# A change to a kernel

A Trainium2 kernel in Tile. Each change is traced through the code before it is run; then its result is given, and at the end why.

## The inputs

From the reference program:

~~~python
D_MODEL = 1024
BATCH = 1
SEQ = 256
DEPTH = 1
D_MIX = D_MODEL
ATTN_HEADS = 8
HEAD_DIM = 64
D_ATTN = ATTN_HEADS * HEAD_DIM
CONV_GROUPS = 8
D_CONV = D_MIX - D_ATTN
CONV_WIDTH = 3
IDX_HEADS = 8
IDX_DIM = 64
MAX_TOPK = 256
Q_BLOCK = 128
PEER_HEADS = 8
PEER_KEYS = 128
PEER_EXPERTS = PEER_KEYS * PEER_KEYS
PEER_HALF = 128
PEER_QDIM = 2 * PEER_HALF
PEER_TOPK = 16
EPS = 1e-6
SPLITS = [D_ATTN, D_ATTN, D_ATTN, D_CONV, D_CONV, D_CONV, IDX_HEADS * IDX_DIM, IDX_DIM, IDX_HEADS]
D_IN = sum(SPLITS)
kernel_name = "hybrid_dsa_shortconv_peer_block"
_drawn_inputs = setup_inputs
def setup_inputs(seed: int = 0) -> dict:
    key = jax.random.key(seed)
    ks = jax.random.split(key, 20)
    f32 = jnp.float32
    nrm = lambda k, shape, s: jax.random.normal(k, shape, f32) * s
    return {
        "x": nrm(ks[0], (BATCH, SEQ, D_MODEL), 1.0),
        "c": nrm(ks[1], (BATCH, D_MODEL), 1.0),
        "norm1_w": 1.0 + nrm(ks[2], (D_MODEL,), 0.02),
        "norm2_w": 1.0 + nrm(ks[3], (D_MODEL,), 0.02),
        "w_ada": nrm(ks[4], (D_MODEL, 6 * D_MODEL), D_MODEL ** -0.5),
        "b_ada": nrm(ks[5], (6 * D_MODEL,), 0.02),
        "w_in": nrm(ks[6], (D_MODEL, D_IN), D_MODEL ** -0.5),
        "q_norm_w": 1.0 + nrm(ks[7], (HEAD_DIM,), 0.02),
        "k_norm_w": 1.0 + nrm(ks[8], (HEAD_DIM,), 0.02),
        "conv_w": nrm(ks[9], (CONV_WIDTH, D_CONV), CONV_WIDTH ** -0.5),
        "conv_b": nrm(ks[10], (D_CONV,), 0.01),
        "attn_out_norm_w": 1.0 + nrm(ks[11], (D_ATTN,), 0.02),
        "conv_out_norm_w": 1.0 + nrm(ks[12], (D_CONV,), 0.02),
        "w_out": nrm(ks[13], (D_MIX, D_MODEL), D_MIX ** -0.5),
        "peer_wq": nrm(ks[14], (D_MODEL, PEER_HEADS * PEER_QDIM), D_MODEL ** -0.5),
        "peer_subkeys": nrm(ks[15], (PEER_HEADS, 2, PEER_KEYS, PEER_HALF), PEER_HALF ** -0.5),
        "peer_u": nrm(ks[16], (PEER_EXPERTS, D_MODEL), D_MODEL ** -0.5),
        "peer_v": nrm(ks[17], (PEER_EXPERTS, D_MODEL), PEER_HEADS ** -0.5),
    }
def setup_inputs(seed=0):
    import zlib
    import numpy as np
    out = dict(_drawn_inputs(seed))
    spreads = {}
    factors = {'norm2_w': 10.736,
     'q_norm_w': 8.0,
     'k_norm_w': 8.0,
     'conv_b': 8.0,
     'attn_out_norm_w': 12.183,
     'conv_out_norm_w': 13.36}
    for name, (base, spread) in spreads.items():
        noise = np.random.default_rng([zlib.crc32(name.encode()), seed]).standard_normal(out[name].shape)
        drawn = base * np.exp(spread * noise) if base else spread * noise
        out[name] = __import__('jax').numpy.asarray(drawn.astype(out[name].dtype))
    for name, factor in factors.items():
        out[name] = (out[name] * factor).astype(out[name].dtype)
    return out
~~~

## The kernel

This version passes the check below. Parts that the changes do not touch are left out, as marked.

~~~python
from contextlib import ExitStack
import numpy as np
import concourse.bass as bass
import concourse.tile as tile
from concourse import mybir
F32 = mybir.dt.float32
F32R = mybir.dt.float32r
I32 = mybir.dt.int32
U32 = mybir.dt.uint32
AF = mybir.ActivationFunctionType
OP = mybir.AluOpType
AX = mybir.AxisListType
PSUM = bass.MemoryType.PSUM
D = 1024
L = 256
KD = D // 128
NT = L // 128
H = 8
HD = 64
EPS = 1e-6
NEG = -3.4028234663852886e38
HID = -1.0e30
IDX_TOPK = 64
IDX_SCALE = (64 ** -0.5) * (8 ** -0.5)
ATT_SCALE = HD ** -0.5
NJ = 128
PAIRS = [16 // (a + 1) for a in range(16)]
NC2 = sum(PAIRS)
GT = 4
AHEAD = 2
BUDGET = 1.4
J0 = 64
ADA_AFTER = {n: 1 for n in (1, 2, 3, 4, 6, 8, 10, 12, 14, 17, 18, 20, 21, 22, 24, 25, 26, 28,
                            29, 30, 31, 32, 33, 34)}
def layout(a):
# ... lines 36 to 42 left out
    cols = [b_ada[1], b_ada[0], a["norm1_w"], b_ada[4], b_ada[3], a["norm2_w"]]
# ... lines 44 to 47 left out
    iw = w[:, :, 3648:3656]
    def stat(z):
        n = z.shape[2] // 128
        return z.reshape(KD, 128, n, 128).transpose(2, 1, 0, 3)
# ... lines 52 to 58 left out
    o["qk_w"] = np.stack([np.tile(a["q_norm_w"], 2), np.tile(a["k_norm_w"], 2)], axis=1)
# ... lines 60 to 67 left out
def flat(ap):
    return ap.rearrange("p a b -> p (a b)")
def body(tc, i, out, dbg=None):
    nc = tc.nc
    ctx = ExitStack()
    def pool(name, bufs=1, **kw):
        return ctx.enter_context(tc.tile_pool(name=name, bufs=bufs, **kw))
    def dump(name, ap):
        if dbg is not None and name in dbg:
            nc.sync.dma_start(out=dbg[name], in_=ap)
# ... lines 78 to 82 left out
    p_mm = pool("p_mm", 2, space=PSUM)
    p_g = pool("p_g", 2, space=PSUM)
    raw_pools = [raws]
    turn = [0]
    def load(src):
        turn[0] += 1
        raw = raw_pools[turn[0] % len(raw_pools)].tile([128, D], F32, name="raw")
        nc.sync.dma_start(out=raw, in_=src)
        return raw
    def split(hi, lo, src):
        nc.scalar.copy(hi, src)
        nc.vector.tensor_tensor(lo, src, hi.bitcast(F32), op=OP.subtract)
    def mm3(ps, a, b, first, last):
        nc.tensor.matmul(ps, a[0], b[0], start=first, stop=False)
        nc.tensor.matmul(ps, a[0], b[1], start=False, stop=False)
        nc.tensor.matmul(ps, a[1], b[0], start=False, stop=last)
# ... lines 99 to 101 left out
    def pump(depth):
        while queue and len(loaded) < depth:
            src, use = queue.pop(0)
            loaded.append((load(src), use))
    def advance():
        pump(1)
        raw, use = loaded.pop(0)
        if use is not None:
            use(raw)
            return
        hi = his.tile([128, D], F32R, name="hi")
        lo = los.tile([128, D], F32R, name="lo")
        split(hi, lo, raw)
        ahead.append((hi, lo))
    def fill(n=AHEAD, depth=1):
        while (queue or loaded) and len(ahead) < n:
            pump(depth)
            advance()
        pump(depth)
    def take():
        fill(1)
        return ahead.pop(0)
    ct = keep.tile([128, KD], F32, name="ct")
    nc.sync.dma_start(out=ct, in_=i["ct"])
    ones = keep.tile([128, 128], F32, name="ones")
    nc.vector.memset(ones, 1.0)
    iota = keep.tile([128, 128], F32, name="iota")
    nc.gpsimd.iota(iota, pattern=[[1, 128]], base=0, channel_multiplier=0,
                   allow_small_or_imprecise_dtypes=True)
    ident = keep.tile([128, 128], F32, name="ident")
    nc.gpsimd.affine_select(out=ident, in_=ones, pattern=[[-1, 128]], compare_op=OP.is_equal,
                            fill=0.0, base=0, channel_multiplier=1)
    eps = keep.tile([128, 1], F32, name="eps")
    nc.vector.memset(eps, EPS)
    sc = keep.tile([128, KD], F32, name="sc")
    xs = keep.tile([128, NT, D], F32, name="xs")
    gate2 = keep.tile([128, D], F32, name="gate2")
    h2h = keep.tile([128, KD, L], F32R, name="h2h")
    h2l = keep.tile([128, KD, L], F32R, name="h2l")
    p1 = ExitStack()
    p1.enter_context(tc.manual_schedule())
    def pool1(name, bufs=1, **kw):
        return p1.enter_context(tc.tile_pool(name=name, bufs=bufs, **kw))
# ... lines 145 to 148 left out
    raw_pools.append(raws1)
    def rstd(dst, ssq, n):
        nc.scalar.activation(out=dst, in_=ssq, func=AF.Sqrt, scale=1.0 / n, bias=eps)
        nc.vector.reciprocal(dst, dst)
    first = [(m, k) for m in (1, 0) for k in range(KD)]
    held = {}
    def ada_load():
        if first:
            mk = first.pop(0)
            held[mk] = load(i["w_ada"][mk])
    ada_load()
    nc.scalar.activation(out=sc, in_=ct, func=AF.Silu)
    for tb in range(NT):
        nc.sync.dma_start(out=xs[:, tb], in_=i["x"][tb * 128:(tb + 1) * 128])
    for _ in range(4):
        ada_load()
    cols = a1.tile([128, 6, KD], F32, name="cols")
    nc.gpsimd.dma_start(out=cols, in_=i["cols"])
    gate1 = a1.tile([128, D], F32, name="gate1")
    nc.gpsimd.memset(gate1, 0.0)
    nc.gpsimd.dma_start(out=gate1[0:1], in_=i["b_gate"][0:1])
    nc.gpsimd.memset(gate2, 0.0)
    nc.gpsimd.dma_start(out=gate2[0:1], in_=i["b_gate"][1:2])
    qkw2 = a1.tile([128, 2], F32, name="qkw2")
    nc.gpsimd.dma_start(out=qkw2, in_=i["qk_w"])
    cw = a1.tile([128, 4, 5], F32, name="cw")
    nc.gpsimd.dma_start(out=cw, in_=i["conv"])
    aow = a1.tile([128, 512], F32, name="aow")
    nc.gpsimd.dma_start(out=aow, in_=i["aow"].broadcast_to([128, 512]))
    def ada_row(acc, k):
        def use(raw):
            nc.vector.scalar_tensor_tensor(acc, raw, sc[:, k:k + 1], acc, op0=OP.mult, op1=OP.add)
        return use
    def fold(col, acc, each=None):
        ps = p_g.tile([128, KD], F32, name="pg")
        for n in range(KD):
            nc.tensor.matmul(ps[:, n:n + 1], acc[:, n * 128:n * 128 + 128], ones[:, 0:1], start=True, stop=True)
        return lambda: nc.vector.tensor_tensor(col, ps, col, op=OP.add)
    def first_row(acc, k):
        def use(raw):
            nc.vector.tensor_scalar(acc, raw, sc[:, k:k + 1], None, op0=OP.mult)
        return use
    acc = [w1.tile([128, D], F32, name=f"acc{m}") for m in range(2)]
    def ada_use(acc, k):
        return (ada_row if k else first_row)(acc, k)
    def ada_scale(m):
        nc.vector.scalar_tensor_tensor(cols[:, m], cols[:, m], 1.0, cols[:, m + 2], op0=OP.add, op1=OP.mult)
    hb = [w1.tile([128, D], F32, name=f"hb{tb}") for tb in range(NT)]
    xr = a1.tile([128, NT], F32, name="xr")
    ss2 = a1.tile([128, NT, 2], F32, name="ss2")
    h1 = [a1.tile([128, KD, L], F32R, name=n) for n in ("h1h", "h1l")]
    e0 = ExitStack()
    hT = e0.enter_context(tc.tile_pool(name="a0", bufs=1)).tile([128, KD, L], F32, name="hT")
    def normed(tb):
        nc.vector.tensor_tensor(xr[:, tb:tb + 1], ss2[:, tb, 0:1], ss2[:, tb, 1:2], op=OP.add)
        rstd(xr[:, tb:tb + 1], xr[:, tb:tb + 1], D)
        for g in range(2):
            s = slice(g * 512, (g + 1) * 512)
            nc.vector.tensor_scalar(hb[tb][:, s], xs[:, tb, s], xr[:, tb:tb + 1], None, op0=OP.mult)
    def sumsq(tb, g):
        s = slice(g * 512, (g + 1) * 512)
        nc.scalar.activation(out=hb[tb][:, s], in_=xs[:, tb, s], func=AF.Square, accum_out=ss2[:, tb, g:g + 1])
    def transposed(tb, use=None):
        for g in range(2):
            pt = p_mm.tile([128, 4, 128], F32, name="mm")
            for k in range(4):
                c = (g * 4 + k) * 128
                nc.tensor.transpose(pt[:, k], hb[tb][:, c:c + 128], ident)
            if use is None:
                nc.scalar.copy(hT[:, g * 4:g * 4 + 4, tb * 128:tb * 128 + 128], pt)
            else:
                use(tb, g, pt)
    folds = []
    for n, (m, k) in enumerate([(m, k) for m in (1, 0) for k in range(KD)]):
        ada_use(acc[m], k)(held.pop((m, k)))
        ada_load()
        if k == KD - 1:
            folds.append(fold(cols[:, 1 - m], acc[m]))
        if n == 2:
            for tb in range(NT):
# ... lines 229 to 234 left out
    W = [(i["w_ik"][0].rearrange("p k c -> p (k c)"), None)]
    W += [(i["w_iq"][n].rearrange("p k c -> p (k c)"), None) for n in range(4)]
    W += [(i["w_kv"][0, u, kh].rearrange("p k c -> p (k c)"), None) for u in range(2) for kh in range(2)]
    W += [(i["w_q"][n].rearrange("p k c -> p (k c)"), None) for n in range(4)]
    W += [(i["w_kv"][1, u, kh].rearrange("p k c -> p (k c)"), None) for u in range(2) for kh in range(2)]
    W += [(i["w_c"][n, z].rearrange("p k c -> p (k c)"), None) for n in range(4) for z in range(3)]
    W += [(i["w_out"][n], None) for n in range(KD)]
    W += [(i["wq"][hp].rearrange("p k c -> p (k c)"), None) for hp in range(16)]
    W += [(i["pu"][j].rearrange("p k c -> p (k c)"), None) for j in range(NJ)]
    ada = [(i["w_ada"][2, k], ada_row(gate1, k)) for k in range(KD)]
    ada += [(i["w_ada"][m, k], ada_use(acc[m - 3], k)) for m in (4, 3) for k in range(KD)]
    for n, w in enumerate(W):
        queue.append(w)
        for _ in range(ADA_AFTER.get(n, 0)):
            queue.append(ada.pop(0))
    assert not ada
    for j in range(NJ):
        if j >= 16 and j % 8 == 0 and j < 80:
            k = (j - 16) // 8
            queue.append((i["w_ada"][5, k], ada_row(gate2, k)))
        queue.append((i["pv"][j], None))
    fill(2, 6)
    for f in folds:
        f()
    ada_scale(0)
    for k in range(KD):
        v = hT[:, k]
        if k % 2 == 0:
            nc.vector.tensor_scalar(v, v, cols[:, 0, k:k + 1], cols[:, 1, k:k + 1], op0=OP.mult, op1=OP.add)
        else:
            nc.scalar.activation(out=v, in_=v, func=AF.Identity, scale=cols[:, 0, k:k + 1],
                                 bias=cols[:, 1, k:k + 1])
        split(h1[0][:, k], h1[1][:, k], v)
    dump("h1h", h1[0].bitcast(F32))
    e0.close()
    wa = pool1("wa", 2)
    a2 = pool1("a2")
    iqT = a1.tile([128, 4, L], F32, name="iqT")
    ikT = a1.tile([128, L], F32, name="ikT")
    iwT = a1.tile([128, L], F32, name="iwT")
    iwt = a1.tile([128, NT, 8], F32, name="iwt")
    kn = a1.tile([128, NT, 512], F32, name="kn")
    vt = a1.tile([128, NT, 512], F32, name="vt")
    kT = a1.tile([128, 4, L], F32, name="kT")
    qT = a1.tile([128, 4, L], F32, name="qT")
    ssk = a1.tile([128, NT, H], F32, name="ssk")
    rk = a1.tile([128, NT, H], F32, name="rk")
    rq = a1.tile([128, NT, H], F32, name="rq")
    qkw = a1.tile([128, 1], F32, name="qkw")
    nc.vector.tensor_scalar(qkw, qkw2[:, 0:1], qkw2[:, 1:2], ATT_SCALE, op0=OP.mult, op1=OP.mult)
    blk = a1.tile([128, 2], F32, name="blk")
    nc.vector.memset(blk, 0.0)
    nc.vector.memset(blk[0:64, 0:1], 1.0)
    nc.vector.memset(blk[64:128, 1:2], 1.0)
    ymh = a1.tile([128, KD, L], F32R, name="ymh")
    yml = a1.tile([128, KD, L], F32R, name="yml")
    yc = a1.tile([128, 4, L], F32, name="yc")
    rc = a1.tile([128, L], F32, name="rc")
    SS = [128 * (tb + 1) for tb in range(NT)]
    TS = [slice(tb * 128, tb * 128 + 128) for tb in range(NT)]
    isc = [a1.tile([128, SS[tb]], F32, name=f"isc{tb}") for tb in range(NT)]
    mb = [a1.tile([128, SS[tb]], F32, name=f"mb{tb}") for tb in range(NT)]
    state = {}
    def four(k):
        pp = (p_g, p_mm)[(k // 2) % 2]
        return pp, ("pg", "mm")[(k // 2) % 2]
    def indexer():
        ps = p_mm.tile([128, NT, 8], F32, name="mm")
        for tb in range(NT):
            nc.tensor.matmul(ps[:, tb], iwT[64:72, TS[tb]], ident[64:72, 64:72], start=True, stop=True)
        nc.vector.tensor_scalar(iwt, ps, IDX_SCALE, None, op0=OP.mult)
        yield
        prev = []
        for hp in range(5):
            cur = []
            if hp < 4:
                n = 0
                for h in (2 * hp, 2 * hp + 1):
                    for tb in range(NT):
                        p = slice((h % 2) * 64, (h % 2) * 64 + 64)
                        pp, tag = four(n)
                        n += 1
                        sp = pp.tile([128, SS[tb]], F32, name=tag)
                        nc.tensor.matmul(sp, iqT[p, hp, TS[tb]], ikT[p, :SS[tb]], start=True, stop=True)
                        cur.append((h, tb, sp))
            nxt = []
            for h, tb, sp in cur:
                rl = wk.tile([128, SS[tb]], F32, name=f"rl{tb}")
                nc.scalar.activation(out=rl, in_=sp, func=AF.Relu)
                nxt.append((h, tb, rl))
            for h, tb, rl in prev:
                if h == 0:
                    nc.vector.tensor_scalar(isc[tb], rl, iwt[:, tb, h:h + 1], None, op0=OP.mult)
                else:
                    nc.vector.scalar_tensor_tensor(isc[tb], rl, iwt[:, tb, h:h + 1], isc[tb],
                                                   op0=OP.mult, op1=OP.add)
            prev = nxt
            yield
        for tb in range(NT):
            nc.gpsimd.affine_select(out=isc[tb], in_=isc[tb], pattern=[[-1, SS[tb]]], compare_op=OP.is_ge,
                                    fill=NEG, base=tb * 128, channel_multiplier=1)
        yield
        mx = [a1.tile([128, 8], F32, name=f"mx{tb}") for tb in range(NT)]
        work = [a1.tile([128, SS[tb]], F32, name=f"work{tb}") for tb in range(NT)]
        cur = isc
        for r in range(IDX_TOPK // 8):
            for tb in range(NT):
                nc.vector.max(out=mx[tb], in_=cur[tb])
            for tb in range(NT):
                nc.vector.match_replace(out=work[tb], in_to_replace=mx[tb], in_values=cur[tb], imm_value=NEG)
            cur = work
            if r % 3:
                yield
        for tb in range(NT):
            nc.vector.tensor_tensor(mb[tb], work[tb], isc[tb], op=OP.is_equal)
        for tb in range(NT):
            nc.vector.tensor_scalar(mb[tb], mb[tb], HID, None, op0=OP.mult)
        state["mask"] = True
        yield
    def norms():
        rstd(rk, ssk, HD)
        rstd(rq, state["pq"], HD)
        for tb in range(NT):
            kv = kn[:, tb].rearrange("p (h d) -> p h d", d=64)
            nc.vector.tensor_tensor(kv, kv, rk[:, tb, :, None].to_broadcast([128, H, HD]), op=OP.mult)
        yield
        for tb in range(NT):
            pt = p_mm.tile([128, 4, 128], F32, name="mm")
            for n in range(4):
                nc.tensor.transpose(pt[:, n], kn[:, tb, n * 128:n * 128 + 128], ident)
            nc.scalar.activation(out=kT[:, :, TS[tb]], in_=pt, func=AF.Copy, scale=qkw)
        yield
    mxs = a1.tile([128, NT, H], F32, name="mxs")
    rs = a1.tile([128, NT, H], F32, name="rs")
    ssa = a1.tile([128, NT], F32, name="ssa")
    ra = a1.tile([128, NT], F32, name="ra")
    nm = a1.tile([128, NT, H], F32, name="nm")
    yas = []
    def attend(tb):
        S, t = SS[tb], TS[tb]
        ml = a2.tile([128, H, S], F32, name=f"ml{tb}")
        for g in range(2):
            for n in range(4):
                h = g * 4 + n
                p = slice((h % 2) * 64, (h % 2) * 64 + 64)
                pp, tag = four(n)
                sp = pp.tile([128, S], F32, name=tag)
                nc.tensor.matmul(sp, qT[p, h // 2, t], kT[p, h // 2, :S], start=True, stop=True)
                nc.vector.tensor_tensor_reduce(out=ml[:, h], in0=sp, in1=mb[tb], scale=1.0, scalar=NEG,
                                               op0=OP.add, op1=OP.max, accum_out=mxs[:, tb, h:h + 1])
            yield
        nc.vector.scalar_tensor_tensor(nm[:, tb], mxs[:, tb], -1.0, rq[:, tb], op0=OP.mult, op1=OP.mult)
        for h in range(H):
            nc.scalar.activation(out=ml[:, h], in_=ml[:, h], func=AF.Exp, scale=rq[:, tb, h:h + 1],
                                 bias=nm[:, tb, h:h + 1], accum_out=rs[:, tb, h:h + 1])
            if h % 2:
                yield
        nc.vector.reciprocal(rs[:, tb], rs[:, tb])
        pts = []
        for g in range(2):
            for sb in range(tb + 1):
                pt = p_mm.tile([128, 4, 128], F32, name="mm")
                for n in range(4):
                    nc.tensor.transpose(pt[:, n], ml[:, g * 4 + n, sb * 128:sb * 128 + 128], ident)
                sT = wa.tile([128, 4, 128], F32, name=f"sT{tb}{sb}")
                nc.scalar.copy(sT, pt)
                pts.append(sT)
            yield
        po = p_g.tile([128, H, HD], F32, name="pg")
        for h in range(H):
            for sb in range(tb + 1):
                nc.tensor.matmul(po[:, h], pts[(h // 4) * (tb + 1) + sb][:, h % 4],
                                 vt[:, sb, h * 64:h * 64 + 64], start=sb == 0, stop=sb == tb)
        ya = wa.tile([128, H, HD], F32, name="ya")
        nc.vector.tensor_tensor(ya, po, rs[:, tb, :, None].to_broadcast([128, H, HD]), op=OP.mult)
        yield
        sq = wk.tile([128, 512], F32, name="sq")
        nc.scalar.activation(out=sq, in_=flat(ya), func=AF.Square, accum_out=ssa[:, tb:tb + 1])
        yas.append(ya)
        yield
    def attend_out():
        rstd(ra, ssa, 512)
        for tb in range(NT):
            nc.vector.scalar_tensor_tensor(flat(yas[tb]), flat(yas[tb]), ra[:, tb:tb + 1], aow,
                                           op0=OP.mult, op1=OP.mult)
        yield
        for tb in range(NT):
            pt = p_mm.tile([128, 4, 128], F32, name="mm")
            for n in range(4):
                nc.tensor.transpose(pt[:, n], flat(yas[tb])[:, n * 128:n * 128 + 128], ident)
            split(ymh[:, 0:4, TS[tb]], yml[:, 0:4, TS[tb]], pt)
        yield
    def ev_copy(dst):
        def f(ps):
            nc.scalar.copy(dst, ps[0])
        return f
    def ev_ik(ps):
        nc.scalar.copy(ikT[0:64], ps[0][0:64])
        nc.scalar.copy(ikT[64:128], ps[0][0:64])
        nc.scalar.copy(iwT[64:72], ps[0][64:72])
    def ev_k(u):
        def f(ps):
            for tb in range(NT):
                dst = kn[:, tb, u * 256:u * 256 + 256]
                nc.scalar.copy(dst, ps[tb])
                sq = wk.tile([128, 4, 64], F32, name="sq")
                nc.scalar.activation(out=flat(sq), in_=dst, func=AF.Square)
                nc.vector.tensor_reduce(out=ssk[:, tb, u * 4:u * 4 + 4], in_=sq, axis=AX.X, op=OP.add)
        return f
    def ev_v(u):
        def f(ps):
            for tb in range(NT):
                nc.scalar.copy(vt[:, tb, u * 256:u * 256 + 256], ps[tb])
        return f
    def ev_q(n):
        def f(ps):
            nc.scalar.copy(qT[:, n], ps[0])
            sq = wk.tile([128, L], F32, name="sq")
            nc.scalar.activation(out=sq, in_=ps[0], func=AF.Square)
            if n == 0:
                state["pq"] = p_acc.tile([128, NT, H], F32, name="acc")
            def stat():
                for tb in range(NT):
                    nc.tensor.matmul(state["pq"][:, tb, 2 * n:2 * n + 2], sq[:, TS[tb]], blk,
                                     start=True, stop=True)
            state["stat"] = stat
        return f
    def ev_cc(n):
        def f(ps):
            state["cc"] = wk.tile([128, L], F32, name="cc")
            nc.scalar.copy(state["cc"], ps[0])
            state["up"] = wk.tile([128, L + 2], F32, name="up")
            nc.gpsimd.memset(state["up"][:, 0:2], 0.0)
        return f
    def ev_cx(n):
        def f(ps):
            up = state["up"]
            nc.vector.tensor_tensor(up[:, 2:], ps[0], state["cc"], op=OP.mult)
            y = yc[:, n]
            nc.vector.tensor_scalar(y, up[:, 0:L], cw[:, n, 0:1], cw[:, n, 3:4], op0=OP.mult, op1=OP.add)
            for j in range(1, 3):
                nc.vector.scalar_tensor_tensor(y, up[:, j:j + L], cw[:, n, j:j + 1], y, op0=OP.mult, op1=OP.add)
        return f
    def ev_cb(n):
        def f(ps):
            y = yc[:, n]
            nc.vector.tensor_tensor(y, ps[0], y, op=OP.mult)
            sq = wk.tile([128, L], F32, name="sq")
            nc.scalar.activation(out=sq, in_=y, func=AF.Square)
            if n == 0:
                state["pss"] = p_acc.tile([128, L], F32, name="acc")
            def stat():
                nc.tensor.matmul(state["pss"], ones, sq, start=n == 0, stop=n == 3)
            state["stat"] = stat
        return f
    def mm_T(ps, w, half):
        for k in range(half * 4, half * 4 + 4):
            s = slice(k * 128, k * 128 + 128)
            mm3(ps[0], (w[0][:, s], w[1][:, s]), (h1[0][:, k], h1[1][:, k]), k == 0, k == KD - 1)
    def mm_kv(kh):
        def f(ps, w, half):
            for k4 in range(half * 2, half * 2 + 2):
                k = kh * 4 + k4
                s = slice(k4 * 256, k4 * 256 + 256)
                for tb in range(NT):
                    mm3(ps[tb], (h1[0][:, k, TS[tb]], h1[1][:, k, TS[tb]]), (w[0][:, s], w[1][:, s]),
                        k == 0, k == KD - 1)
        return f
    jobs = [(mm_T, 1, ev_ik)]
    jobs += [(mm_T, 1, ev_copy(iqT[:, n])) for n in range(4)]
    for u in range(2):
        jobs += [(mm_kv(0), 2, None), (mm_kv(1), 0, ev_k(u))]
    jobs += [(mm_T, 1, ev_q(n)) for n in range(4)]
    for u in range(2):
        jobs += [(mm_kv(0), 2, None), (mm_kv(1), 0, ev_v(u))]
    for n in range(4):
        jobs += [(mm_T, 1, ev_cc(n)), (mm_T, 1, ev_cx(n)), (mm_T, 1, ev_cb(n))]
    side = []
    starts = {5: indexer(), 14: norms()}
    pend = None
    ps = None
    mid = None
    late = []
    for n, (mm, banks, ev) in enumerate(jobs):
        if n in starts:
            side.append(starts[n])
        if state.pop("mask", False):
            late += [attend(0), attend(1)]
        w = take()
        fill(AHEAD, 6)
        if banks:
            ps = [p_acc.tile([128, 256], F32, name="acc") for _ in range(banks)]
        mm(ps, w, 0)
        stat = state.pop("stat", None)
        if stat is not None:
            stat()
        if late and next(late[0], 0) == 0:
            late.pop(0)
        mm(ps, w, 1)
        if pend is not None:
            pend()
        pend = (lambda ev=ev, ps=ps: ev(ps)) if ev is not None else None
        if len(late) > 1 and next(late[1], 0) == 0:
            late.pop(1)
        for z in list(side):
            if next(z, 0) == 0:
                side.remove(z)
    pend()
    def row_done(acc):
        for n in range(2):
            s = slice(n * 512, (n + 1) * 512)
            ps = p_mm.tile([128, 512], F32, name="mm")
            nc.tensor.matmul(ps, ones, acc[:, s], start=True, stop=True)
            nc.scalar.copy(acc[:, s], ps)
    def conv_out():
        rstd(rc, state["pss"], 512)
        for n in range(4):
            y = yc[:, n]
            nc.vector.tensor_tensor(y, y, rc, op=OP.mult)
            nc.scalar.activation(out=ymh[:, 4 + n], in_=y, func=AF.Copy, scale=cw[:, n, 4:5])
            nc.vector.scalar_tensor_tensor(yml[:, 4 + n], y, cw[:, n, 4:5], ymh[:, 4 + n].bitcast(F32),
                                           op0=OP.mult, op1=OP.subtract)
    state.pop("stat")()
    while late:
        for z in list(late):
            if next(z, 0) == 0:
                late.remove(z)
    for _ in attend_out():
        pass
    conv_out()
    row_done(gate1)
    po = [[p_acc.tile([128, 512], F32, name="acc") for _ in range(2)] for _ in range(NT)]
    def out_proj(n, tb, w, ds=(0, 1)):
        k = n
        t = TS[tb]
        for d in ds:
            s = slice(d * 512, d * 512 + 512)
            mm3(po[tb][d], (ymh[:, k, t], yml[:, k, t]), (w[0][:, s], w[1][:, s]), n == 0, n == KD - 1)
    ws = {}
    for n in range(KD):
        ws[n] = take()
        fill(min(AHEAD, KD - 1 - n), 6)
        if n < KD - 2:
            for tb in range(NT):
                out_proj(n, tb, ws[n])
    dump("ymh", ymh.bitcast(F32))
    def after(tb):
        for d in range(2):
            s = slice(d * 512, d * 512 + 512)
            tmp = wa.tile([128, 512], F32, name="tmp", tag="ya")
            nc.vector.tensor_tensor(tmp, po[tb][d], gate1[:, s], op=OP.mult)
            nc.vector.tensor_tensor(xs[:, tb, s], xs[:, tb, s], tmp, op=OP.add)
            sumsq(tb, d)
    for m in (4, 3):
        fold(cols[:, 7 - m], acc[m - 3])()
    ada_scale(3)
    def second(tb, g, pt):
        v = wa.tile([128, 4, 128], F32, name="v", tag="sT00")
        for z in range(4):
            k = g * 4 + z
            if z % 2:
                nc.scalar.activation(out=v[:, z], in_=pt[:, z], func=AF.Identity, scale=cols[:, 3, k:k + 1],
                                     bias=cols[:, 4, k:k + 1])
            else:
                nc.vector.tensor_scalar(v[:, z], pt[:, z], cols[:, 3, k:k + 1], cols[:, 4, k:k + 1],
                                        op0=OP.mult, op1=OP.add)
        s = (slice(None), slice(g * 4, g * 4 + 4), TS[tb])
        split(h2h[s], h2l[s], v)
    for tb in range(NT):
        for d in range(2):
            for n in range(KD - 2, KD):
                out_proj(n, tb, ws[n], (d,))
        after(tb)
        if tb == 0:
            normed(tb)
    transposed(0, second)
    normed(1)
    transposed(1, second)
    dump("x1", xs)
    dump("h2h", h2h.bitcast(F32))
    raw_pools.pop()
    fill(AHEAD)
    p1.close()
    B0 = pool("B0").tile([128, NJ // 2, L], F32, name="B0")
    tr = pool("tr")
    gw = pool("gw", 2)
    Ti = tr.tile([128, L], F32, name="Ti")
    Tj = tr.tile([128, L], F32, name="Tj")
    Tg = tr.tile([128, L], F32, name="Tg")
    p2 = ExitStack()
    r1 = p2.enter_context(tc.tile_pool(name="r1", bufs=1))
    r2 = p2.enter_context(tc.tile_pool(name="r2", bufs=2))
    def retrieve():
        skT = r1.tile([128, 16, 128], F32, name="skT")
        nc.scalar.dma_start(out=skT, in_=i["sk"])
        v16 = [r1.tile([128, 16, 16], F32, name=f"v16{tb}") for tb in range(NT)]
        x16 = [r1.tile([128, 16, 16], U32, name=f"x16{tb}") for tb in range(NT)]
        def top16(items, tag):
# ... lines 633 to 637 left out
            for n, (c, v, x) in enumerate(items):
                w = r2.tile([128, c.shape[-1]], F32, name=f"{tag}{n}")
                nc.vector.match_replace(out=w, in_to_replace=v[:, 0:8], in_values=c, imm_value=NEG)
                ws.append(w)
            for w, (c, v, x) in zip(ws, items):
                nc.vector.max(out=v[:, 8:16], in_=w)
            for w, (c, v, x) in zip(ws, items):
                nc.vector.max_index(out=x[:, 8:16], in_max=v[:, 8:16], in_values=w)
        def stage1(hp, sg):
            top16([(sg[:, tb], v16[tb][:, hp], x16[tb][:, hp]) for tb in range(NT)], "wv")
        def scores(hp, pqT):
            ps = p_acc.tile([128, NT, 128], F32, name="acc")
            for tb in range(NT):
                nc.tensor.matmul(ps[:, tb], pqT[:, tb * 128:tb * 128 + 128], skT[:, hp], start=True, stop=True)
            sg = r2.tile([128, NT, 128], F32, name="sg", bufs=10)
            nc.scalar.copy(sg, ps)
            todo.append((hp, sg))
        todo = []
        prev = None
        for hp in range(16):
            w = take()
            fill()
            ps = p_mm.tile([128, L], F32, name="mm")
            for k in range(KD):
                s = slice(k * 128, k * 128 + 128)
                mm3(ps, (w[0][:, s], w[1][:, s]), (h2h[:, k], h2l[:, k]), k == 0, k == KD - 1)
                if k == 3 and prev is not None:
                    scores(hp - 1, prev)
            prev = r2.tile([128, L], F32, name="pqT")
            nc.scalar.copy(prev, ps)
            if hp > 2 and hp % 3:
                stage1(*todo.pop(0))
        scores(15, prev)
        yield 0
# ... lines 672 to 674 left out
        TB = range(NT)
        vv = [v16[tb].rearrange("p (h z) k -> p h z k", z=2) for tb in TB]
        xf = [r1.tile([128, 16, 16], F32, name=f"xf{tb}") for tb in TB]
        xv = [z.rearrange("p (h z) k -> p h z k", z=2) for z in xf]
        for tb in TB:
            nc.vector.tensor_copy(xf[tb], x16[tb])
        for tb in TB:
            nc.vector.tensor_scalar(xv[tb][:, :, 0], xv[tb][:, :, 0], 128.0, None, op0=OP.mult)
        yield 1.2
        cv = [r1.tile([128, H, NC2], F32, name=f"cv{tb}") for tb in TB]
        ce = [r1.tile([128, H, NC2], F32, name=f"ce{tb}") for tb in TB]
# ... lines 686 to 709 left out
        tv = [r1.tile([128, H, 16], F32, name=f"tv{tb}") for tb in TB]
        tx = [r1.tile([128, H, 16], U32, name=f"tx{tb}") for tb in TB]
# ... lines 712 to 714 left out
        tf = [r1.tile([128, H, 16], F32, name=f"tf{tb}") for tb in TB]
        gg = [r1.tile([128, H, 16], F32, name=f"gg{tb}") for tb in TB]
        gs = [r1.tile([128, H], F32, name=f"gs{tb}") for tb in TB]
        ef = [r1.tile([128, H, 16], F32, name=f"ef{tb}") for tb in TB]
        for tb in TB:
# ... lines 720 to 723 left out
        for tb in TB:
            for h in range(H):
                for k in range(16):
                    ju = r2.tile([128, NC2], F32, name="ju")
# ... lines 728 to 735 left out
            ei = r1.tile([128, 128], I32, name="ei")
            nc.vector.tensor_copy(ei, flat(ef[tb]))
            yield 0.8
            ih = r1.tile([128, 128], I32, name="ih")
            nc.vector.tensor_scalar(ih, ei, 7, None, op0=OP.arith_shift_right)
            nc.vector.tensor_scalar(ei, ei, 127, None, op0=OP.bitwise_and)
            fi = r1.tile([128, 2, 128], F32, name="fi")
            nc.vector.tensor_copy(fi[:, 0], ih)
            nc.vector.tensor_copy(fi[:, 1], ei)
            pt = p_acc.tile([128, 3, 128], F32, name="acc")
# ... lines 746 to 754 left out
    def Bj(j):
        return B0[:, j] if j < NJ // 2 else B1[:, j - NJ // 2]
    def u_tile(j, done):
        w = take()
        fill()
        ps = p_mm.tile([128, L], F32, name="mm")
# ... lines 761 to 766 left out
        if done > 0:
            ge = gw.tile([128, L], F32, name="ge")
            nc.scalar.activation(out=ge[:, :done], in_=ps[:, :done], func=AF.Gelu_apprx_tanh)
            nc.vector.tensor_tensor(b[:, :done], b[:, :done], ge[:, :done], op=OP.mult)
    def g_tile(g, j):
        ps = p_g.tile([128, GT, 128], F32, name="pg")
        oi = gw.tile([128, GT, 128], F32, name="oi")
        oj = gw.tile([128, GT, 128], F32, name="oj")
# ... lines 775 to 781 left out
        hb = NJ // 2
# ... lines 783 to 799 left out
    for _ in gen:
# ... lines 801 to 803 left out
    B1 = pool("B1").tile([128, NJ // 2, L], F32, name="B1")
# ... lines 805 to 811 left out
    po = [[p_acc.tile([128, 512], F32, name="acc") for _ in range(2)] for _ in range(NT)]
    for j in range(NJ):
        v = take()
        fill()
        wh = gw.tile([128, L], F32R, name="wh", tag="oi")
        wl = gw.tile([128, L], F32R, name="wl", tag="oj")
        split(wh, wl, Bj(j))
        for tb in range(NT):
# ... lines 820 to 825 left out
    for tb in range(NT):
        for d in range(2):
            s = slice(d * 512, d * 512 + 512)
            tmp = gw.tile([128, 512], F32, name="oj")
# ... lines 830 to 833 left out
def kernel(**inputs):
# ... lines 835 to 838 left out
    for name, a in layout({n: np.asarray(z) for n, z in inputs.items()}).items():
        arrays[f"in_{name}_dram"] = a
        ins[name] = nc.dram_tensor(f"in_{name}_dram", a.shape, mybir.dt.from_np(a.dtype),
                                   kind="ExternalInput").ap()
    out = nc.dram_tensor("out_0_dram", (L, D), F32, kind="ExternalOutput").ap()
# ... lines 844 to 848 left out
~~~

## The check

Each version is built for the chip and then run in the instruction-level simulator with its race detector on. The run must end, and the outputs must be finite and agree with the reference within bounds. A version can fail by a data race, a semaphore race, a deadlock, NaN or inf, wrong values, a read of memory that it has not written, or a refusal by the build. The simulator fills memory that was never written with NaN and refuses most reads of bytes that still belong to an earlier tile. Tile gives a tile its slot at its first write; tiles of one tag take their slots in the order in which the code first writes them, while other ready work may be reordered; a deadlock over slots is found when the kernel is built.

## Change 1, to the kernel above

~~~diff
--- before.py
+++ after.py
@@ -208,16 +208,13 @@
     def sumsq(tb, g):
         s = slice(g * 512, (g + 1) * 512)
         nc.scalar.activation(out=hb[tb][:, s], in_=xs[:, tb, s], func=AF.Square, accum_out=ss2[:, tb, g:g + 1])
-    def transposed(tb, use=None):
+    def transposed(tb):
         for g in range(2):
             pt = p_mm.tile([128, 4, 128], F32, name="mm")
             for k in range(4):
                 c = (g * 4 + k) * 128
                 nc.tensor.transpose(pt[:, k], hb[tb][:, c:c + 128], ident)
-            if use is None:
-                nc.scalar.copy(hT[:, g * 4:g * 4 + 4, tb * 128:tb * 128 + 128], pt)
-            else:
-                use(tb, g, pt)
+            nc.scalar.copy(hT[:, g * 4:g * 4 + 4, tb * 128:tb * 128 + 128], pt)
     folds = []
     for n, (m, k) in enumerate([(m, k) for m in (1, 0) for k in range(KD)]):
         ada_use(acc[m], k)(held.pop((m, k)))
@@ -236,9 +233,9 @@
     W += [(i["w_iq"][n].rearrange("p k c -> p (k c)"), None) for n in range(4)]
     W += [(i["w_kv"][0, u, kh].rearrange("p k c -> p (k c)"), None) for u in range(2) for kh in range(2)]
     W += [(i["w_q"][n].rearrange("p k c -> p (k c)"), None) for n in range(4)]
+    W += [(i["w_c"][n, z].rearrange("p k c -> p (k c)"), None) for n in range(4) for z in range(3)]
     W += [(i["w_kv"][1, u, kh].rearrange("p k c -> p (k c)"), None) for u in range(2) for kh in range(2)]
-    W += [(i["w_c"][n, z].rearrange("p k c -> p (k c)"), None) for n in range(4) for z in range(3)]
-    W += [(i["w_out"][n], None) for n in range(KD)]
+    W += [(i["w_out"][(n + 4) % KD], None) for n in range(KD)]
     W += [(i["wq"][hp].rearrange("p k c -> p (k c)"), None) for hp in range(16)]
     W += [(i["pu"][j].rearrange("p k c -> p (k c)"), None) for j in range(NJ)]
     ada = [(i["w_ada"][2, k], ada_row(gate1, k)) for k in range(KD)]
@@ -303,7 +300,7 @@
         for tb in range(NT):
             nc.tensor.matmul(ps[:, tb], iwT[64:72, TS[tb]], ident[64:72, 64:72], start=True, stop=True)
         nc.vector.tensor_scalar(iwt, ps, IDX_SCALE, None, op0=OP.mult)
-        yield
+        yield 1
         prev = []
         for hp in range(5):
             cur = []
@@ -329,11 +326,11 @@
                     nc.vector.scalar_tensor_tensor(isc[tb], rl, iwt[:, tb, h:h + 1], isc[tb],
                                                    op0=OP.mult, op1=OP.add)
             prev = nxt
-            yield
+            yield 1
         for tb in range(NT):
             nc.gpsimd.affine_select(out=isc[tb], in_=isc[tb], pattern=[[-1, SS[tb]]], compare_op=OP.is_ge,
                                     fill=NEG, base=tb * 128, channel_multiplier=1)
-        yield
+        yield 1
         mx = [a1.tile([128, 8], F32, name=f"mx{tb}") for tb in range(NT)]
         work = [a1.tile([128, SS[tb]], F32, name=f"work{tb}") for tb in range(NT)]
         cur = isc
@@ -344,26 +341,26 @@
                 nc.vector.match_replace(out=work[tb], in_to_replace=mx[tb], in_values=cur[tb], imm_value=NEG)
             cur = work
             if r % 3:
-                yield
+                yield 1
         for tb in range(NT):
             nc.vector.tensor_tensor(mb[tb], work[tb], isc[tb], op=OP.is_equal)
         for tb in range(NT):
             nc.vector.tensor_scalar(mb[tb], mb[tb], HID, None, op0=OP.mult)
         state["mask"] = True
-        yield
+        yield 1
     def norms():
         rstd(rk, ssk, HD)
         rstd(rq, state["pq"], HD)
         for tb in range(NT):
             kv = kn[:, tb].rearrange("p (h d) -> p h d", d=64)
             nc.vector.tensor_tensor(kv, kv, rk[:, tb, :, None].to_broadcast([128, H, HD]), op=OP.mult)
-        yield
+        yield 1
         for tb in range(NT):
             pt = p_mm.tile([128, 4, 128], F32, name="mm")
             for n in range(4):
                 nc.tensor.transpose(pt[:, n], kn[:, tb, n * 128:n * 128 + 128], ident)
             nc.scalar.activation(out=kT[:, :, TS[tb]], in_=pt, func=AF.Copy, scale=qkw)
-        yield
+        yield 1
     mxs = a1.tile([128, NT, H], F32, name="mxs")
     rs = a1.tile([128, NT, H], F32, name="rs")
     ssa = a1.tile([128, NT], F32, name="ssa")
@@ -382,13 +379,13 @@
                 nc.tensor.matmul(sp, qT[p, h // 2, t], kT[p, h // 2, :S], start=True, stop=True)
                 nc.vector.tensor_tensor_reduce(out=ml[:, h], in0=sp, in1=mb[tb], scale=1.0, scalar=NEG,
                                                op0=OP.add, op1=OP.max, accum_out=mxs[:, tb, h:h + 1])
-            yield
+            yield 1
         nc.vector.scalar_tensor_tensor(nm[:, tb], mxs[:, tb], -1.0, rq[:, tb], op0=OP.mult, op1=OP.mult)
         for h in range(H):
             nc.scalar.activation(out=ml[:, h], in_=ml[:, h], func=AF.Exp, scale=rq[:, tb, h:h + 1],
                                  bias=nm[:, tb, h:h + 1], accum_out=rs[:, tb, h:h + 1])
             if h % 2:
-                yield
+                yield 1
         nc.vector.reciprocal(rs[:, tb], rs[:, tb])
         pts = []
         for g in range(2):
@@ -399,7 +396,9 @@
                 sT = wa.tile([128, 4, 128], F32, name=f"sT{tb}{sb}")
                 nc.scalar.copy(sT, pt)
                 pts.append(sT)
-            yield
+            yield 1
+        while "v" not in state:
+            yield 1
         po = p_g.tile([128, H, HD], F32, name="pg")
         for h in range(H):
             for sb in range(tb + 1):
@@ -407,23 +406,38 @@
                                  vt[:, sb, h * 64:h * 64 + 64], start=sb == 0, stop=sb == tb)
         ya = wa.tile([128, H, HD], F32, name="ya")
         nc.vector.tensor_tensor(ya, po, rs[:, tb, :, None].to_broadcast([128, H, HD]), op=OP.mult)
-        yield
+        yield 1
         sq = wk.tile([128, 512], F32, name="sq")
         nc.scalar.activation(out=sq, in_=flat(ya), func=AF.Square, accum_out=ssa[:, tb:tb + 1])
         yas.append(ya)
-        yield
+        yield 1
     def attend_out():
         rstd(ra, ssa, 512)
         for tb in range(NT):
             nc.vector.scalar_tensor_tensor(flat(yas[tb]), flat(yas[tb]), ra[:, tb:tb + 1], aow,
                                            op0=OP.mult, op1=OP.mult)
-        yield
+        yield 1
         for tb in range(NT):
             pt = p_mm.tile([128, 4, 128], F32, name="mm")
             for n in range(4):
                 nc.tensor.transpose(pt[:, n], flat(yas[tb])[:, n * 128:n * 128 + 128], ident)
             split(ymh[:, 0:4, TS[tb]], yml[:, 0:4, TS[tb]], pt)
-        yield
+        yield 1
+    def conv_out():
+        yield 1
+        nc.scalar.activation(out=rc, in_=state["pss"], func=AF.Sqrt, scale=1.0 / 512, bias=eps)
+        nc.vector.reciprocal(rc, rc)
+        yield 1
+        for n in range(4):
+            y = yc[:, n]
+            nc.vector.tensor_tensor(y, y, rc, op=OP.mult)
+            nc.scalar.activation(out=ymh[:, 4 + n], in_=y, func=AF.Copy, scale=cw[:, n, 4:5])
+            if n % 2:
+                yield 1
+        for n in range(4):
+            nc.vector.scalar_tensor_tensor(yml[:, 4 + n], yc[:, n], cw[:, n, 4:5], ymh[:, 4 + n].bitcast(F32),
+                                           op0=OP.mult, op1=OP.subtract)
+        yield 1
     def ev_copy(dst):
         def f(ps):
             nc.scalar.copy(dst, ps[0])
@@ -505,21 +519,24 @@
     for u in range(2):
         jobs += [(mm_kv(0), 2, None), (mm_kv(1), 0, ev_k(u))]
     jobs += [(mm_T, 1, ev_q(n)) for n in range(4)]
+    for n in range(4):
+        jobs += [(mm_T, 1, ev_cc(n)), (mm_T, 1, ev_cx(n)), (mm_T, 1, ev_cb(n))]
     for u in range(2):
         jobs += [(mm_kv(0), 2, None), (mm_kv(1), 0, ev_v(u))]
-    for n in range(4):
-        jobs += [(mm_T, 1, ev_cc(n)), (mm_T, 1, ev_cx(n)), (mm_T, 1, ev_cb(n))]
     side = []
-    starts = {5: indexer(), 14: norms()}
+    starts = {5: indexer(), 14: norms(), 25: conv_out()}
     pend = None
     ps = None
     mid = None
-    late = []
+    late = {}
+    def step(tb):
+        if tb in late and next(late[tb], 0) == 0:
+            late.pop(tb)
     for n, (mm, banks, ev) in enumerate(jobs):
         if n in starts:
             side.append(starts[n])
         if state.pop("mask", False):
-            late += [attend(0), attend(1)]
+            late[0], late[1] = attend(0), attend(1)
         w = take()
         fill(AHEAD, 6)
         if banks:
@@ -528,55 +545,45 @@
         stat = state.pop("stat", None)
         if stat is not None:
             stat()
-        if late and next(late[0], 0) == 0:
-            late.pop(0)
+        step(0)
         mm(ps, w, 1)
         if pend is not None:
             pend()
         pend = (lambda ev=ev, ps=ps: ev(ps)) if ev is not None else None
-        if len(late) > 1 and next(late[1], 0) == 0:
-            late.pop(1)
+        step(1)
         for z in list(side):
             if next(z, 0) == 0:
                 side.remove(z)
     pend()
+    state["v"] = True
     def row_done(acc):
         for n in range(2):
             s = slice(n * 512, (n + 1) * 512)
             ps = p_mm.tile([128, 512], F32, name="mm")
             nc.tensor.matmul(ps, ones, acc[:, s], start=True, stop=True)
             nc.scalar.copy(acc[:, s], ps)
-    def conv_out():
-        rstd(rc, state["pss"], 512)
-        for n in range(4):
-            y = yc[:, n]
-            nc.vector.tensor_tensor(y, y, rc, op=OP.mult)
-            nc.scalar.activation(out=ymh[:, 4 + n], in_=y, func=AF.Copy, scale=cw[:, n, 4:5])
-            nc.vector.scalar_tensor_tensor(yml[:, 4 + n], y, cw[:, n, 4:5], ymh[:, 4 + n].bitcast(F32),
-                                           op0=OP.mult, op1=OP.subtract)
-    state.pop("stat")()
-    while late:
-        for z in list(late):
-            if next(z, 0) == 0:
-                late.remove(z)
-    for _ in attend_out():
-        pass
-    conv_out()
-    row_done(gate1)
     po = [[p_acc.tile([128, 512], F32, name="acc") for _ in range(2)] for _ in range(NT)]
     def out_proj(n, tb, w, ds=(0, 1)):
-        k = n
+        k = (n + 4) % KD
         t = TS[tb]
         for d in ds:
             s = slice(d * 512, d * 512 + 512)
             mm3(po[tb][d], (ymh[:, k, t], yml[:, k, t]), (w[0][:, s], w[1][:, s]), n == 0, n == KD - 1)
     ws = {}
+    fin = None
     for n in range(KD):
         ws[n] = take()
         fill(min(AHEAD, KD - 1 - n), 6)
         if n < KD - 2:
             for tb in range(NT):
                 out_proj(n, tb, ws[n])
+                step(tb)
+        if n == 0:
+            row_done(gate1)
+        if not late and fin is None:
+            fin = attend_out()
+        if fin is not None:
+            next(fin, None)
     dump("ymh", ymh.bitcast(F32))
     def after(tb):
         for d in range(2):
@@ -588,18 +595,31 @@
     for m in (4, 3):
         fold(cols[:, 7 - m], acc[m - 3])()
     ada_scale(3)
-    def second(tb, g, pt):
-        v = wa.tile([128, 4, 128], F32, name="v", tag="sT00")
-        for z in range(4):
-            k = g * 4 + z
-            if z % 2:
-                nc.scalar.activation(out=v[:, z], in_=pt[:, z], func=AF.Identity, scale=cols[:, 3, k:k + 1],
-                                     bias=cols[:, 4, k:k + 1])
-            else:
-                nc.vector.tensor_scalar(v[:, z], pt[:, z], cols[:, 3, k:k + 1], cols[:, 4, k:k + 1],
-                                        op0=OP.mult, op1=OP.add)
-        s = (slice(None), slice(g * 4, g * 4 + 4), TS[tb])
-        split(h2h[s], h2l[s], v)
+    def second(tb):
+        vs = []
+        pts = []
+        for g in range(2):
+            pt = (p_mm, p_g)[g].tile([128, 4, 128], F32, name=("mm", "pg")[g])
+            for k in range(4):
+                c = (g * 4 + k) * 128
+                nc.tensor.transpose(pt[:, k], hb[tb][:, c:c + 128], ident)
+            pts.append(pt)
+        for g in (1, 0):
+            v = wa.tile([128, 4, 128], F32, name="v", tag="sT00")
+            for z in range(4):
+                k = g * 4 + z
+                if g:
+                    nc.scalar.activation(out=v[:, z], in_=pts[g][:, z], func=AF.Identity,
+                                         scale=cols[:, 3, k:k + 1], bias=cols[:, 4, k:k + 1])
+                else:
+                    nc.vector.tensor_scalar(v[:, z], pts[g][:, z], cols[:, 3, k:k + 1], cols[:, 4, k:k + 1],
+                                            op0=OP.mult, op1=OP.add)
+            vs.append((g, v))
+        yield 1
+        for g, v in reversed(vs):
+            s = (slice(None), slice(g * 4, g * 4 + 4), TS[tb])
+            split(h2h[s], h2l[s], v)
+        yield 1
     for tb in range(NT):
         for d in range(2):
             for n in range(KD - 2, KD):
@@ -607,9 +627,12 @@
         after(tb)
         if tb == 0:
             normed(tb)
-    transposed(0, second)
+    gens = [second(tb) for tb in range(NT)]
+    next(gens[0])
     normed(1)
-    transposed(1, second)
+    next(gens[0])
+    next(gens[1])
+    next(gens[1])
     dump("x1", xs)
     dump("h2h", h2h.bitcast(F32))
     raw_pools.pop()
~~~

### Trace

1. The hunks, in order.
   - `transposed` loses `use`; it touches tag `mm`, `hb` and `hT`.
   - `W`: the twelve `w_c` loads move ahead of `w_kv[1]`, and `w_out` is loaded as `(n + 4) % KD`.
   - `yield` becomes `yield 1` in `indexer`, `norms`, `attend` and `attend_out`.
   - `attend` gains `while "v" not in state: yield 1` before its `po` (tag `pg`, reads `vt`).
   - `conv_out` becomes a generator over `rc`, `state["pss"]`, `yc`, `ymh[:, 4:8]` and `yml[:, 4:8]`.
   - `jobs`: conv jobs precede v jobs. `starts` gets `25: conv_out()`, and `late` becomes a dict driven by `step`.
   - After the loop, `state["v"]` is set. The old `conv_out`, the last `stat` call, the drain of `late` and the direct `attend_out` call go.
   - `out_proj` uses `k = (n + 4) % KD`. The `w_out` loop now steps `attend`, `row_done` and `attend_out`.
   - `second` becomes a generator using tags `mm`, `pg` and `sT00`, driven by four `next` calls.

2. Does the weight order match the job order? `W` runs ik at 0, iq at 1-4, k at 5-8, q at 9-12, `w_c` at 13-24 and v at 25-28. `jobs` has 1 + 4 + 4 + 4 + 12 + 4 = 29 entries, indices 0 to 28, in the same kinds. Then `w_out[(n+4)%8]` meets `k = (n + 4) % KD`: n=0 gives row block 4, n=3 gives 7, n=4 gives 0 and n=7 gives 3. Data and weights agree.

3. Does `yield 1` change a drive? The tests are `next(z, 0) == 0`. A bare `yield` returned None, which is not 0, and 1 is not 0 either. Exhaustion alone yields 0, so behaviour is equal.

4. Is `pq` complete for `norms` at 14? `ev_q(3)` belongs to job 12, runs as `pend` in job 13, and its `stat` runs between the halves of job 14. `norms` first runs at the end of job 14, so `rstd(rq, state["pq"], HD)` follows all four statistics.

5. Is `pss` complete when read? `ev_cb(3)` is job 24's evacuation and runs in job 25. Its `stat`, `start=n == 0, stop=n == 3`, runs in job 26 between `mm(ps, w, 0)` and `mm(ps, w, 1)`. `conv_out` joins at 25, stops at its first `yield 1` at the end of 25, and reads `state["pss"]` at the end of 26. The dropped `state.pop("stat")()` after the loop is therefore no longer owed. For banks, job 25 holds `pss`, job 24's tile and two new ones, four `acc` tiles. That equals job 13's earlier demand of `pq`, job 12's tile and two, so the peak does not grow. By job 27 the printed read of `pss` has been issued.

6. Does `attend` wait long enough for `vt`? `indexer` starts at 5: one step there, hp 0-4 in jobs 6-10, `affine_select` in 11, rounds in 12-16 and the mask in 17. `late` is filled at 18. For tb=0: scores in 18 and 19, exponentials in 20-23, transposes in 24 and 25, then idle yields in 26-28. `ev_v(0)` runs in job 27 and `ev_v(1)` in the final `pend()`, after which `state["v"] = True` is set. The `po` matmuls thus come after both writers. The held `sT00` tiles are two, matching `wa` with 2 buffers; the same count holds for each of `sT10` and `sT11`.

7. Does `attend_out` finish before `ymh[:, 0:4]` is used? n=0: both generators compute `po` and `ya`. n=1: the squares. n=2: both end, `late` is empty, `fin` is made, and its first `next` scales. n=3: transposes and the split into `ymh`/`yml[:, 0:4]`. The first use is n=4 with k=0, which comes later. This closes in the code's order.

8. Does `conv_out` finish before `ymh`/`yml[:, 4:8]` is used at n=0? Count its resumptions. Its only driver is `for z in list(side)` at the end of each job, and it enters `side` at n=25, so it is resumed at the ends of jobs 25, 26, 27 and 28: four times.
   - Resumption 1 (25): stops at the opening `yield 1`.
   - Resumption 2 (26): `Sqrt` and `reciprocal` on `rc`, stop.
   - Resumption 3 (27): n=0 and n=1 multiply `yc` and write `ymh[:, 4]` and `ymh[:, 5]`; `if n % 2` stops at n=1.
   - Resumption 4 (28): n=2 and n=3 write `ymh[:, 6]` and `ymh[:, 7]`; n=3 is odd, so it stops there too.
   - Resumption 5 would run the second loop, which writes `yml[:, 4 + n]`.

9. Is there a fifth resumption? After the job loop come `pend()`, `state["v"] = True`, `row_done`'s definition, `po`, `out_proj` and the `w_out` loop. That loop calls `step(tb)`, which looks only in `late`, and `next(fin, None)`, where `fin` is `attend_out()`. `side` is not touched again in this fully printed stretch, and the local name `conv_out` is not called again. The removed code ran `conv_out()` whole. So the four `yml[:, 4 + n]` subtractions are never issued.

10. Who else writes `yml[:, 4:8]`? `yml` is made by `a1.tile([128, KD, L], F32R, name="yml")`, with no memset. `attend_out` splits into `yml[:, 0:4, ...]` only. Nothing else names it as a destination.

11. Who reads it? `out_proj(0, tb, ws[0])` has k=4 and calls `mm3` with `(ymh[:, k, t], yml[:, k, t])`; the third matmul takes `a[1]`, which is `yml[:, 4, t]`, as its stationary operand. At that point even `yml[:, 0:4]` is unwritten, as step 7 puts that at n=3, so the tile has had no write at all. n=1, 2 and 3 read k=5, 6 and 7 the same way. This depends on no schedule. A value from such bytes would be the fill's NaN, but the faulty read itself comes before any NaN result.

12. Remaining places, briefly. `row_done(gate1)` at n=0: the gate1 rows are queued after W entries 1 to 12, so they are accumulated long before. In `second`, the two `pt` tiles sit in `p_mm` and `p_g`, each [128, 4, 128] fp32, 2 KiB per partition, exactly the bank the Trainium skill gives for one matmul output. Its two `v` tiles fill the two `sT00` slots and are split by the second `next(gens[0])` before `gens[1]` writes new ones. `normed(1)` precedes `next(gens[1])`, so `hb[1]` is normalised before its transposes. These hold.

13. Weighing: one fault, certain on every schedule. `conv_out` needs five resumptions and gets four, leaving the low half of the conv channels unwritten when `out_proj(0, ...)` reads it. The expected first failure is a read of never-written memory; NaN is the nearest alternative if such a read were let through.

Verdict before the run: it reads memory that it has not written, or goes out of bounds (chance of passing: 3 in 100).

### Result

The version read memory that it had not written, or went out of bounds.

~~~text
RuntimeError: Attempt to read data for sbuf tensor yml_313 (id: 72) accessed memory that's uninitialized
~~~

## Trying a fix

Steps 8, 9 and 11 found this fault: the message's `yml_313` is `yml`, whose slices 4 to 7 need the fifth resumption of `conv_out`, while jobs 25 to 28 supply four. The repair must finish `side` before `out_proj(0, ...)`; draining it after `pend()` keeps the interleaving.

~~~diff
--- before.py
+++ after.py
@@ -557,4 +557,7 @@
     pend()
     state["v"] = True
+    for z in side:
+        for _ in z:
+            pass
     def row_done(acc):
         for n in range(2):
~~~

After job 28 only `conv_out` is left in `side`, so the drain issues its four subtractions and ends it. They read `yc` and `ymh[:, 4:8]`, already written, and take no new tile or PSUM bank. The `attend` and `attend_out` counts stay as they were, with `ymh[:, 0:4]` filled at n=3. The remaining risk is a slot or order fault behind the early stop, above all in the new `second`; its two tiles per tag fit, so a pass is likely. Chance of passing: 90 in 100.

The patched version passed the check.

The run confirms that the unfinished `conv_out` was what failed; the patched version was not run on a chip. The drain cures the fault and keeps the change: the last four subtractions, which have no `yield` between them, are now issued after job 28. `if n == 1:` for `if n % 2:` in `conv_out` would also issue them by the end of job 28 (not run). "its two tiles per tag fit" is wrong: one `second` takes two tiles under `sT00`, but one each under `mm` and `pg`.

## Why change 1 failed

The deciding rule, that a generator runs only as far as it is resumed, is Python's. Before the change the plain call `conv_out()` issued the whole body ahead of the projection, which protected these reads. A chip would be harmed too: the missing writes leave stale SBUF bytes in the products (not run).

The trace in hindsight. Steps 8 to 11 decided it.

The message settles that the read is refused before any NaN result. The pass of the patched version supports the other closings, such as the wait on `state["v"]` and the order of `attend_out` before k=0, in the simulator alone.

To carry over. When a plain call becomes a generator stepped by a loop of fixed length, count its resumptions from its start index to the loop's end against those that it needs to issue its last write. Where they are too few, check that something resumes it far enough before its outputs are read.
